# A change to a kernel

A Trainium2 kernel in raw Bass. Each change is traced through the code before it is run; then its result is given, and at the end why.

## The inputs

From the reference program:

~~~python
D_MODEL = 1024
BATCH = 1
SEQ = 1024
DEPTH = 1
DEC_BATCH = 8
DEC_SEQ = 8
PAST_LEN = 1024
PAGE_SIZE = 128
N_META = 16
EPS = 1e-6
ROPE_THETA = 10000.0
MLA_HEADS = 8
Q_LORA = 256
KV_LORA = 128
NOPE_DIM = 64
ROPE_DIM = 32
V_DIM = 64
MLA_SCALE = 1.0 / math.sqrt(NOPE_DIM + ROPE_DIM)
Q_BLOCK = 128
RET_HEADS = 8
RET_DK = 64
RET_DV = 64
RET_CHUNK = 128
MIX_WIDTH = MLA_HEADS * V_DIM + RET_HEADS * RET_DV
IN_WIDTH = Q_LORA + KV_LORA + ROPE_DIM + 3 * RET_HEADS * RET_DK + RET_HEADS * RET_DV
PEER_HEADS = 8
N_KEYS = 128
N_EXPERTS = N_KEYS * N_KEYS
PEER_KEY_DIM = 128
PEER_TOPK = 16
PEER_BLOCK = 128
kernel_name = 'hymba_mla_retention_peer_step'
_drawn_inputs = setup_inputs
def setup_inputs(seed: int = 0) -> dict:
    key = jax.random.key(seed)
    ks = jax.random.split(key, 24)
    n_pages = PAST_LEN // PAGE_SIZE
    n_used = DEC_BATCH * n_pages
    n_pool = (n_used * 5) // 4
    nrm = lambda k, shp, sc: jax.random.normal(k, shp, jnp.float32) * sc
    gain = lambda k, n: 1.0 + 0.02 * jax.random.normal(k, (DEPTH, n), jnp.float32)
    page_table = jax.random.permutation(ks[5], n_pool)[:n_used].astype(jnp.int32).reshape(DEC_BATCH, n_pages)
    return {
        'x_prompt': nrm(ks[0], (BATCH, SEQ, D_MODEL), 1.0),
        'x_sample': nrm(ks[1], (DEC_BATCH, DEC_SEQ, D_MODEL), 1.0),
        'cache_ckv': nrm(ks[2], (DEPTH, n_pool, PAGE_SIZE, KV_LORA), 1.0),
        'cache_krope': nrm(ks[3], (DEPTH, n_pool, PAGE_SIZE, ROPE_DIM), 1.0),
        'state_ret': nrm(ks[4], (DEPTH, DEC_BATCH, RET_HEADS, RET_DK, RET_DV), 0.1),
        'page_table': page_table,
        'meta_tokens': nrm(ks[6], (N_META, D_MODEL), 1.0),
        'g_mix': gain(ks[7], D_MODEL),
        'w_in': nrm(ks[8], (DEPTH, D_MODEL, IN_WIDTH), D_MODEL ** -0.5),
        'g_q': gain(ks[9], Q_LORA),
        'w_uq': nrm(ks[10], (DEPTH, Q_LORA, MLA_HEADS, NOPE_DIM + ROPE_DIM), Q_LORA ** -0.5),
        'g_kv': gain(ks[11], KV_LORA),
        'w_uk': nrm(ks[12], (DEPTH, KV_LORA, MLA_HEADS, NOPE_DIM), KV_LORA ** -0.5),
        'w_uv': nrm(ks[13], (DEPTH, KV_LORA, MLA_HEADS, V_DIM), KV_LORA ** -0.5),
        'w_out': nrm(ks[14], (DEPTH, MIX_WIDTH, D_MODEL), MIX_WIDTH ** -0.5),
        'g_ffn': gain(ks[15], D_MODEL),
        'w_query': nrm(ks[16], (DEPTH, D_MODEL, PEER_HEADS * PEER_KEY_DIM), D_MODEL ** -0.5),
        'sub_keys': nrm(ks[17], (DEPTH, PEER_HEADS, 2, N_KEYS, PEER_KEY_DIM // 2), (PEER_KEY_DIM // 2) ** -0.5),
        'u_experts': nrm(ks[18], (DEPTH, N_EXPERTS, D_MODEL), D_MODEL ** -0.5),
        'v_experts': nrm(ks[19], (DEPTH, N_EXPERTS, D_MODEL), 0.5),
        'g_final': 1.0 + 0.02 * jax.random.normal(ks[20], (D_MODEL,), jnp.float32),
    }
def setup_inputs(seed=0):
    import zlib
    import numpy as np
    out = dict(_drawn_inputs(seed))
    spreads = {}
    factors = {'g_q': 5.784, 'g_final': 2.935}
    for name, (base, spread) in spreads.items():
        noise = np.random.default_rng([zlib.crc32(name.encode()), seed]).standard_normal(out[name].shape)
        drawn = base * np.exp(spread * noise) if base else spread * noise
        out[name] = __import__('jax').numpy.asarray(drawn.astype(out[name].dtype))
    for name, factor in factors.items():
        out[name] = (out[name] * factor).astype(out[name].dtype)
    return out
~~~

## The kernel

This version passes the check below. Parts that the changes do not touch are left out, as marked.

~~~python
from collections import deque
from contextlib import ExitStack
import numpy as np
import concourse.bass as bass
from concourse import mybir
F32 = mybir.dt.float32
BF16 = mybir.dt.bfloat16
U32 = mybir.dt.uint32
U16 = mybir.dt.uint16
I32 = mybir.dt.int32
ACT = mybir.ActivationFunctionType
ALU = mybir.AluOpType
AX = mybir.AxisListType.X
P = 128
D = 1024
NCH = D // P
SEQ = 1024
N_META = 16
NTILE = SEQ // P
SMP = NTILE + 1
DEC_B, DEC_T = 8, 8
NSMP = DEC_B * DEC_T
H = 8
Q_LORA, KV, NOPE, ROPE, VD = 256, 128, 64, 32, 64
IN_W = Q_LORA + KV + ROPE + 4 * H * 64
C_KV, C_KR, C_RQ, C_RK, C_RV, C_RG = 256, 384, 416, 928, 1440, 1952
SCALE = (NOPE + ROPE) ** -0.5
EPS = 1e-6
PAGES = 8
NPOOL = 80
TOPK = 16
# ... lines 32 to 46 stand in the diff
KEPT = (1, 3, 4, 5, 6, 7)
# ... lines 48 to 59 stand in the diff
    INTO[_k] = (_c, _t)
PARTS = dict(prep=6, kv=5, q=6, att=37, ret=12, out=11, norm2=4, query=13, quart=6, ldx=1, ldw=1, top=20, meta=4, atts=68, rets=21, lda=1, ldb=1,
             ldc=25, lds=2, sts=16)
def tile_of(s):
    return min(s // P, NTILE) + 1
def last_slot(t):
    return P * t - 1 if t <= NTILE else NSLOT - 1
def on_dve(s):
    return s < P * NTILE and 3 <= s % P < 57 and s % P % 3 == 2
BY_PE = [s for s in range(NSLOT) if not on_dve(s)]
BY_DVE = [s for s in range(NSLOT) if on_dve(s)]
NTH = {s: i for q in (BY_PE, BY_DVE) for i, s in enumerate(q)}
def stage(st, t):
    n = len(ITEMS[t]) + 1 if st == "items" else PARTS[st]
    return [(st, t, k) for k in range(n)]
def mixed(a, b):
    out, j = [], 0
    for i, x in enumerate(a):
# ... lines 78 to 80 left out
            j += 1
    return out + b[j:]
def ring():
# ... lines 84 to 92 stand in the diff
        last[i] = s
    return homes
def pieces(t):
    return 4 if t == 1 else 2 if t < SMP else 1
def plan():
    turns = [[] for _ in range(NSLOT + LAG + 4)]
    def spread(items, lo, hi):
        for i, x in enumerate(items):
            turns[lo + i * (hi - lo) // len(items)].append(x)
    top = lambda t, piece: stage("top", 4 * t + piece)
    prep = lambda n: [x for j in range(len(PASSES[n])) for x in stage("prep", 4 * n + j)]
# ... lines 104 to 115 left out
    for n, at, end in ((1, 8, 164), (2, 182, 4 * P + 28)):
# ... lines 117 to 121 left out
        at = P * (t - 1)
# ... lines 123 to 131 left out
    at = P * (NTILE - 2)
# ... lines 133 to 148 left out
def build(nc, A, marks):
    new_marks, totals = {}, {}
    ctx = ExitStack()
    with ctx:
        def sb(name, shape, dt=F32):
            return ctx.enter_context(nc.sbuf_tensor(name, shape, dt))
# ... lines 155 to 173 left out
        pr = sb("pr", [P, IN_W])
# ... lines 175 to 177 left out
        scr = sb("scr", [P, 1152])
        ckvS = sb("ckvS", [P, KV])
        krS = sb("krS", [P, ROPE])
# ... lines 181 to 192 stand in the diff
        bpos = sb("bpos", [P, H, TOPK], U32)
        bposf = sb("bposf", [P, H, TOPK])
        ef = sb("ef", [P, H, TOPK])
        gd = sb("gd", [P, H, TOPK])
# ... lines 197 to 208 left out
        R = sb("R", [P, NR, D])
        PS = ctx.enter_context(nc.psum_tensor("PS", [P, 8 * 512], F32))
        prd = nc.dram_tensor("prd", (SMP * P, IN_W), F32).ap()
        def bank(b, lo=0, hi=512):
            return PS[:, 512 * b + lo:512 * b + hi]
# ... lines 214 to 217 left out
            return 4 * (h % 2) + h // 2
        def cross_at(h):
            return 512 * (h % 2) + 64 * (h // 2)
# ... lines 221 to 236 stand in the diff
        def ones(n):
            return krg[32 * n + 32:32 * n + 33, 512:512 + P]
        HOMES = ring()
        def home(s):
            return HOMES[s][0]
        def pair(s):
            return R[:, 2 * home(s):2 * home(s) + 2, :].rearrange("p a d -> p (a d)")
        def spent(c, s):
            return (dve_done, c.at("dve", f"x{s}")) if on_dve(s) else (pe_done, c.at("pe", f"v{s}"))
        def gate_of(s):
            t = tile_of(s)
            return gateS[:, s - P * NTILE:s - P * NTILE + 1] if t == SMP else gate[:, t % 2, s % P:s % P + 1]
# ... lines 249 to 256 stand in the diff
            return krS[:] if t else gd[:].rearrange("p h k -> p (h k)")[:, 0:ROPE]
        def source(t, lo, hi):
            if t:
                return pr[:, lo:hi]
            at = lo - 256 if lo < 512 else lo - 512
            return held[:, at:at + hi - lo]
        X_IN = {1: xb[:, 1, :], 0: SC[:, 0:D], 2: xb[:, 0, :]}
# ... lines 264 to 287 stand in the diff
            return R[:, m % 4, :] if t == 1 else wring[:, m % 3, :]
# ... lines 289 to 295 stand in the diff
             "pg", "cv0", "cv1", "gfin"]
        S = {n: ctx.enter_context(nc.semaphore(n + "_done" if n in ("dve", "act", "pe", "pool") else n)) for n in names}
        dve_done, act_done, pe_done, pool_done = S["dve"], S["act"], S["pe"], S["pool"]
# ... lines 299 to 301 left out
            def count(self, name=None, s=None, by=1):
                s = s or self.own
                totals[s] = totals.get(s, 0) + by
                if name is not None:
                    assert (s, name) not in new_marks, (s, name)
                    new_marks[(s, name)] = totals[s]
                return by
            def at(self, s, name):
                assert not marks or (s, name) in marks, (s, name)
                return marks.get((s, name), 1)
# ... lines 312 to 314 left out
        def run(steps, peer):
# ... lines 316 to 331 left out
            for g, items in enumerate(TURNS):
# ... lines 333 to 337 left out
        def _(e):
            c = Counter("sp")
            def dma(out, in_, s, name):
                e.dma_start(out, in_).then_inc(S[s], c.count(name, s, 16))
            x_rows = A["x_prompt"].rearrange("b t d -> (b t) d")
            dma(xb[:, 1, :], x_rows[0:P, :], "px0", "x0_0")
# ... lines 344 to 350 stand in the diff
            dma(trigs[:, 0, :], A["c_trig"][0:P, :], "trg0", "t0")
            dma(trigs[:, 1, :], A["c_trig"][P:2 * P, :], "trg1", "t1")
            dma(gkv[:], A["g_kv"].rearrange("o k -> (o k)").partition_broadcast(P), "early", "gkv")
            dma(w_uq[:], A["w_uq"].rearrange("o (c p) h d -> p (o c) (h d)", p=P), "ld_w", "w_uq")
            dma(ukT[:], A["t_uk"], "ld_w", "ukT")
# ... lines 356 to 362 stand in the diff
            dma(fold[:], A["c_fold"], "const", "fold")
            dma(iota[:], A["c_iota"], "const", "iota")
# ... lines 365 to 367 left out
            def prep(p, nj):
                n, j = nj // 4, nj % 4
                yield from p.to(0)
                if n == 0 and j == 2:
                    e.wait_ge(pe_done, c.at("pe", "xT0_0_1"))
                    dma(p_in(n, j), x_rows[P:2 * P, :], "px2", "x0_2")
            def ldx(p, n):
                yield from p.to(0)
# ... lines 376 to 383 stand in the diff
                if n == 1:
# ... lines 385 to 401 stand in the diff
                        dma(prd[P * t:P * t + P, lo:hi], place[:, 0:hi - lo], sem, f"{t}_{k}")
                    elif t == 0 and k in (KEPT[0], KEPT[-1]):
                        lo = WCH if k == KEPT[0] else WCH * KEPT[1]
                        e.wait_ge(act_done, c.at("act", f"P{n}_{i}"))
                        dma(prd[0:P, lo:hi], source(0, lo, hi), "pr0st", "pr0" if k == KEPT[-1] else None)
# ... lines 407 to 426 left out
            def lda(p, t):
# ... lines 428 to 432 left out
                dma(pr[:, 0:2 * WCH], prd[row:row + P, 0:2 * WCH], "pr", f"{t}")
                dma(trigs[:, t % 2, :], A["c_trig"][row:row + P, :], f"trg{t % 2}", f"t{t}")
            def parked(t, k):
                if t == SMP and k in KEPT:
                    e.wait_ge(S["pr0st"], c.at("pr0st", "pr0"))
                else:
                    stored(PARKED[k, t % SMP])
            def ldb(p, t):
                yield from p.to(0)
                for k in range(2, NWC):
                    parked(t, k)
                row = P * (t % SMP)
# ... lines 445 to 451 stand in the diff
                for a in range(2):
                    for b in range(DEC_B):
# ... lines 454 to 460 stand in the diff
                    for f in range(4):
                        yield from p.to(17 + 4 * b + f)
                        if b == 0 and f == 0:
                            e.wait_ge(S["pg"], c.at("pg", "pages"))
# ... lines 465 to 473 left out
            def load_cache(b, lo=0, hi=PAGES):
                for j in range(lo, hi):
                    i = PAGES * b + j
                    page = e.value_load(pgt[0:1, i:i + 1], min_val=0, max_val=NPOOL - 1)
                    dma(cachev[b % 2][:, P * j:P * j + P],
# ... lines 479 to 496 left out
            def load_w(t, m, p):
# ... lines 498 to 503 left out
                elif t == 1:
                    e.wait_ge(pe_done, c.at("pe", f"P0_{ITEMS[0].index((1, 2))}"))
                elif t == 2:
                    e.wait_ge(S["pr0st"], c.at("pr0st", "pr0"))
                    e.wait_ge(pe_done, c.at("pe", "meta su"))
                else:
                    e.wait_ge(pe_done, c.at("pe", f"used q{t - 1}_{NCH - 1}"))
# ... lines 511 to 560 left out
            def load_x(t):
                if t > 2:
                    e.wait_ge(S[f"y{t % 2}"], c.at(f"y{t % 2}", f"y{t - 2}"))
# ... lines 564 to 570 left out
            for s in ("kv_out", "y0", "y1", "st_out"):
                e.wait_ge(S[s], totals[s])
        @block.gpsimd
        def _(e):
# ... lines 575 to 581 left out
            def gather(dst, table, index, s, name):
                e.indirect_dma_start(dst, None, table, bass.IndirectOffsetOnAxis(ap=index, axis=0)).then_inc(
# ... lines 584 to 587 left out
            def peer(s):
# ... lines 589 to 591 left out
                if s < RN and home(s) < 2:
                    e.wait_ge(pe_done, c.at("pe", f"used q1_{home(s) + 2}"))
                elif s < RN:
                    e.wait_ge(pe_done, c.at("pe", f"P0_{max(i for i, x in enumerate(ITEMS[0]) if x[0] == home(s))}"))
                elif HOMES[s][1] is None:
                    e.wait_ge(pe_done, c.at("pe", f"P2_{len(ITEMS[2]) - 1}"))
# ... lines 598 to 606 left out
        def _(e):
            c = Counter("pe")
            mm = e.matmul
# ... lines 610 to 613 left out
            def prep(p, nj):
                n, j = nj // 4, nj % 4
                for f in range(2):
                    yield from p.to(2 + 2 * f)
                    if f == 0:
                        e.wait_ge(dve_done, c.at("dve", f"xn{n}_{j}"))
                        if n == 0 and j == 0:
                            e.wait_ge(S["ld_id"], c.at("ld_id", "gq"))
                        if n and j == 0:
                            e.wait_ge(act_done, c.at("act", f"P{n - 1}_{len(ITEMS[n - 1]) - 1}"))
# ... lines 624 to 627 left out
                    transposes(lambda k: p_xn(n, j)[:, 512 * f + P * k:512 * f + P * k + P], 4,
                               lambda k: p_turn(n, j, f)[:, P * k:P * k + P]).then_inc(pe_done, c.count(f"xT{n}_{j}_{f}"))
            def items(p, n):
# ... lines 631 to 637 stand in the diff
                    if i >= (1 if n else 2):
# ... lines 639 to 648 stand in the diff
                e.wait_ge(dve_done, c.at("dve", f"kv{t}"))
                if t == 1:
                    e.wait_ge(act_done, c.at("act", "kvT0"))
# ... lines 652 to 654 left out
                m = e.transpose(bank(5, P, 2 * P)[0:ROPE, :], kr_of(t), ident[:])
# ... lines 656 to 660 left out
            def meta(p, t):
# ... lines 662 to 664 left out
                for q in range(4):
                    m = mm(bank(5, P * q, P * q + P), ckvT[:, 144 + P * q:272 + P * q],
                           source(0, C_RV + P * q, C_RV + P * q + P), start=True, stop=True)
                m.then_inc(pe_done, c.count("meta su"))
            def q(p, t):
                yield from p.to(0)
                e.wait_ge(act_done, c.at("act", f"kvT{t}"))
                if t == 1:
                    e.wait_ge(S["ld_w"], c.at("ld_w", "w"))
# ... lines 674 to 684 left out
                transposes(lambda h: scr[:, 512 + ROPE * h:512 + ROPE * h + ROPE], H,
                           lambda h: two(6)[0:ROPE, P * h:P * h + P]).then_inc(pe_done, c.count(f"qrT{t}"))
# ... lines 687 to 693 left out
            def att(p, t):
# ... lines 695 to 707 left out
                for h in range(H):
                    yield from p.to(4 * h)
                    if h == 0:
                        e.wait_ge(act_done, c.at("act", f"qlat{t}"))
                        e.wait_ge(S["ckvr"], c.at("ckvr", f"{t}"))
                    else:
                        e.wait_ge(dve_done, c.at("dve", f"nb{t}_{h - 1}"))
                    for lo in range(0, n, 512):
                        hi = min(lo + 512, n)
                        mm(PS[:, S0 + lo:S0 + hi], B1[:, P * h:P * h + P], ckvT[:, lo:hi], start=True, stop=False)
                        m = mm(PS[:, S0 + lo:S0 + hi], T1[0:ROPE, P * h:P * h + P], krT[:, lo:hi], start=False, stop=True)
                    m.then_inc(pe_done, c.count(f"S{t}_{h}"))
# ... lines 720 to 772 left out
            def atts(p, t):
# ... lines 774 to 780 left out
                for b in range(DEC_B):
# ... lines 782 to 784 left out
                    else:
                        e.wait_ge(act_done, c.at("act", f"qlat{t}"))
                        e.wait_ge(S["ckvr"], c.at("ckvr", f"{t}"))
                    e.wait_ge(S[f"cv{b % 2}"], c.at(f"cv{b % 2}", f"k{b}7"))
                    transposes(lambda k: cachev[b % 2][:, P * k:P * k + P], 8,
                               lambda k: two(5)[:, P * k:P * k + P]).then_inc(pe_done, c.count(f"s kT{b}"))
                    transposes(lambda k: krc[b % 2][:, ROPE * k:ROPE * k + ROPE], 8,
                               lambda k: two(2)[0:ROPE, P * k:P * k + P]).then_inc(pe_done, c.count(f"s krT{b}"))
# ... lines 793 to 802 left out
                    mm(at, qr, krT[:, DEC_T * b:DEC_T * b + DEC_T], start=False, stop=True).then_inc(
# ... lines 804 to 817 left out
            def rets(p, t):
# ... lines 819 to 830 left out
                e.wait_ge(S["st_in"], c.at("st_in", f"s1{DEC_B - 1}"))
# ... lines 832 to 847 left out
            def out(p, t):
# ... lines 849 to 856 left out
                for k in range(NCH):
# ... lines 858 to 862 left out
                    e.wait_ge(S[f"w{m % w_bufs(t)}"], c.at(f"w{m % w_bufs(t)}", f"o{t}_{k}"))
# ... lines 864 to 867 left out
            def norm2(p, t):
                yield from p.to(0)
                e.wait_ge(dve_done, c.at("dve", f"res{t}"))
                if t == 1:
                    e.wait_ge(S["const"], c.at("const", "all"))
# ... lines 873 to 880 left out
            def query(p, t):
                for k in range(NCH):
# ... lines 883 to 887 left out
                    e.wait_ge(S[f"w{m % w_bufs(t)}"], c.at(f"w{m % w_bufs(t)}", f"q{t}_{k}"))
# ... lines 889 to 903 left out
            def quart(p, j):
# ... lines 905 to 909 left out
                e.wait_ge(S[f"w{2 * (j % 2)}"], c.at(f"w{2 * (j % 2)}", f"q1_{j}"))
# ... lines 911 to 926 left out
            def peer(g):
# ... lines 928 to 934 left out
                if s == 0:
                    e.wait_ge(act_done, c.at("act", f"P0_{len(ITEMS[0]) - 1}"))
# ... lines 937 to 944 left out
        def _(e):
# ... lines 946 to 949 left out
            def root(dst, ss, scale, name, eps=0):
                settle()
                act(dst, ss, ACT.Sqrt, bias=epsc[:, eps:eps + 1], scale=scale).then_inc(act_done, c.count(name))
            def prep(p, nj):
                n, j = nj // 4, nj % 4
                yield from p.to(0)
                e.wait_ge(S[f"px{j}"], c.at(f"px{j}", f"x{n}_{j}"))
                if n and j == 0:
# ... lines 958 to 975 stand in the diff
            def kv(p, t):
                yield from p.to(0)
                if t >= 2:
                    e.wait_ge(S["pr"], c.at("pr", f"{t}"))
                settle()
                if t:
                    act(scr[:, 0:Q_LORA], pr[:, 0:Q_LORA], ACT.Square, scale=Q_LORA ** -0.5,
                        accum_out=small[:, 2:3]).then_inc(act_done, c.count())
                act(scr[:, C_KV:C_KV + KV], source(t, C_KV, C_KV + KV), ACT.Square, scale=KV ** -0.5,
                    accum_out=small[:, 3:4]).then_inc(act_done, c.count())
# ... lines 986 to 993 left out
                if t == 0:
                    frm, dst = slice(NSMP, NSMP + N_META), slice(0, N_META)
                elif t == SMP:
                    e.wait_ge(pe_done, c.at("pe", f"S{NTILE}_{H - 1}"))
                    frm, dst = slice(0, NSMP), slice(0, NSMP)
                else:
                    frm, dst = slice(0, P), slice(N_META + P * (t - 1), N_META + P * t)
                act(ckvT[:, dst], bank(5, 0, P)[:, frm], ACT.Copy).then_inc(act_done, c.count())
                act(krT[:, dst], bank(5, P, 2 * P)[0:ROPE, frm], ACT.Copy).then_inc(act_done, c.count(f"kvT{t}" if t == 0 else None))
# ... lines 1003 to 1006 left out
            def q(p, t):
# ... lines 1008 to 1020 left out
                if t == SMP:
                    act(T1[0:ROPE, :].rearrange("p (t h) -> p h t", h=H),
                        two(6)[0:ROPE, :].rearrange("p (h t) -> p h t", h=H), ACT.Copy).then_inc(act_done, c.count())
                else:
                    act(T1[0:ROPE, :], two(6)[0:ROPE, :], ACT.Copy).then_inc(act_done, c.count())
                yield from p.to(5)
                e.wait_ge(pe_done, c.at("pe", f"qlat{t}"))
                dst = B1[:].rearrange("p (t q s) -> p s q t" if t == SMP else "p (q s t) -> p s q t", q=4, s=2)
                act(dst, two(2).rearrange("p (s q t) -> p s q t", s=2, q=4), ACT.Copy).then_inc(act_done, c.count(f"qlat{t}"))
            def att(p, t):
# ... lines 1031 to 1046 left out
                for h in range(H + 1):
# ... lines 1048 to 1053 left out
                    if h < H:
                        e.wait_ge(dve_done, c.at("dve", f"nb{t}_{h}"))
                        act(PP[:, 0:n], PP[:, 0:n], ACT.Exp, bias=small[:, 21:22], scale=SCALE,
                            accum_out=small[:, 48 + h:49 + h]).then_inc(act_done, c.count(f"p{t}_{h}"))
# ... lines 1058 to 1064 left out
            def squares(t, n):
                e.wait_ge(dve_done, c.at("dve", f"o{t}"))
                act(PP[0:n, 0:512], scr[0:n, 0:512], ACT.Square).then_inc(act_done, c.count())
# ... lines 1068 to 1078 left out
            def atts(p, t):
# ... lines 1080 to 1083 left out
                for b in range(DEC_B):
# ... lines 1085 to 1088 left out
                    act(kcT, two(5), ACT.Copy).then_inc(act_done, c.count(f"s kT{b}"))
                    yield from p.to(8 * b + 4)
                    e.wait_ge(dve_done, c.at("dve", f"s nb{b}"))
                    act(PP[0:64, 0:D + DEC_T], PP[0:64, 0:D + DEC_T], ACT.Exp, bias=small[0:64, 21:22], scale=SCALE,
                        accum_out=small[0:64, 22:23]).then_inc(act_done, c.count(f"s p{b}"))
# ... lines 1094 to 1126 left out
            def norm2(p, t):
                yield from p.to(0)
                e.wait_ge(dve_done, c.at("dve", f"res{t}"))
                act(scr[:, 0:D], xb[:, t % 2, :], ACT.Square, accum_out=small[:, 24:25]).then_inc(act_done, c.count())
# ... lines 1131 to 1134 left out
            def query(p, t):
                yield from p.to(8)
                e.wait_ge(pe_done, c.at("pe", f"used q{t}_{NCH - 1}"))
# ... lines 1138 to 1199 left out
        def _(e):
            c = Counter("dve")
            tt, ts, stt, red = e.tensor_tensor, e.tensor_scalar, e.scalar_tensor_tensor, e.tensor_reduce
# ... lines 1203 to 1241 left out
            def kv(p, t):
# ... lines 1243 to 1249 left out
                e.wait_ge(S[f"trg{t % 2}"], c.at(f"trg{t % 2}", f"t{t}"))
# ... lines 1251 to 1254 left out
                stt(ckv_of(t), source(t, C_KV, C_KV + KV), small[:, 5:6], gkv[:], ALU.mult, ALU.mult).then_inc(dve_done, c.count())
# ... lines 1256 to 1260 left out
            def meta(p, t):
                yield from p.to(0)
                e.wait_ge(S["const"], c.at("const", "all"))
                e.wait_ge(act_done, c.at("act", f"P0_{ITEMS[0].index((KEPT[-1], 0))}"))
# ... lines 1265 to 1268 left out
                tt(hv(ckvT[:, 144:656]), hv(ckvR[:, 256:768]), hb3(kdm[:]), ALU.mult).then_inc(dve_done, c.count("meta kd"))
# ... lines 1270 to 1279 left out
            def att(p, t):
                n = P * t + N_META
                for h in range(H):
                    yield from p.to(4 * h + 1)
                    e.wait_ge(pe_done, c.at("pe", f"S{t}_{h}"))
                    lo = NKEY - n
# ... lines 1286 to 1288 left out
                    ts(small[:, 21:22], small[:, 20:21], -SCALE, None, ALU.mult).then_inc(dve_done, c.count(f"nb{t}_{h}"))
# ... lines 1290 to 1292 left out
            def rotate_r(p, t):
                yield from p.to(0)
                e.wait_ge(pe_done, c.at("pe", f"lat{t}_{H - 1}" if t < SMP else "s mla"))
                if t > 1:
                    e.wait_ge(S["prb"], c.at("prb", f"{t}"))
# ... lines 1298 to 1301 left out
            def decayed(t):
                settle()
                tt(hv(scr[:, 512:1024]), hv(pr[:, C_RK:C_RK + 512]), hb3(kdecc), ALU.mult).then_inc(dve_done, c.count(f"kd{t}"))
            def masked(t):
                e.wait_ge(pe_done, c.at("pe", f"inner{t}"))
                tt(PP[:, 0:1024].rearrange("p (h i) -> p h i", h=H), two(2).rearrange("p (h i) -> p h i", h=H),
                   dmat[:], ALU.mult).then_inc(dve_done, c.count(f"innerT{t}"))
            def by_half(x):
                return x.rearrange("p (q s e) -> p s q e", q=4, s=2)
            def crossed(t, n):
                e.wait_ge(pe_done, c.at("pe", f"cross{t}"))
                for a in range(2):
                    src = bank(6 + a, 0, 256)[0:n, :].rearrange("p (q e) -> p q e", q=4)
                    f = crossc[0:n, :].rearrange("p (q s) -> p s q", s=2)[:, a, :].unsqueeze(2).to_broadcast([n, 4, 64])
                    tt(by_half(scr[0:n, 0:512])[:, a, :, :], src, f, ALU.mult).then_inc(dve_done, c.count())
# ... lines 1317 to 1320 left out
            def head_sums(t, n):
                e.wait_ge(act_done, c.at("act", f"tanh{t}"))
                red(small[0:n, 8:16], hv(PP[0:n, 0:512]), AX, ALU.add).then_inc(dve_done, c.count(f"hnss{t}"))
                stt(PP[0:n, 512:1024], PP[0:n, 512:1024], 1.0, pr[0:n, C_RG:C_RG + 512], ALU.add, ALU.mult).then_inc(
                    dve_done, c.count())
            def gated(t, n):
# ... lines 1327 to 1329 left out
                tt(hv(scr[0:n, 0:512]), hv(scr[0:n, 0:512]), hb3(small[:, 8:16], n), ALU.mult).then_inc(dve_done, c.count())
# ... lines 1331 to 1333 left out
                tt(hb[0:n, t % 2, 512:1024], scr[0:n, 0:512], PP[0:n, 512:1024], ALU.mult).then_inc(dve_done, c.count(f"ret{t}"))
            def ret(p, t):
# ... lines 1336 to 1342 left out
                tt(state[:], state[:], gchunk.unsqueeze(2).to_broadcast([P, 4, 64]), ALU.mult).then_inc(dve_done, c.count())
# ... lines 1344 to 1353 left out
            def atts(p, t):
                for b in range(DEC_B):
                    yield from p.to(8 * b + 1)
                    e.wait_ge(pe_done, c.at("pe", f"s krT{b}"))
                    e.tensor_copy(krcT, two(2)[0:ROPE, :]).then_inc(dve_done, c.count(f"s krT{b}"))
                    yield from p.to(8 * b + 3)
                    if b == 0:
                        e.wait_ge(S["late"], c.at("late", "all"))
                    e.wait_ge(pe_done, c.at("pe", f"s S{b}"))
# ... lines 1363 to 1366 left out
                    ts(small[0:64, 21:22], small[0:64, 20:21], -SCALE, None, ALU.mult).then_inc(dve_done, c.count(f"s nb{b}"))
# ... lines 1368 to 1371 left out
                    ts(PP[0:64, 0:n], PP[0:64, 0:n], small[0:64, 23:24], None, ALU.mult).then_inc(dve_done, c.count(f"s p{b}"))
            def rets(p, t):
                def begin(b):
                    if b >= 2:
                        e.wait_ge(pe_done, c.at("pe", f"s su{b - 2}"))
                    ts(kdb[:, 512 * (b % 2):512 * (b % 2) + 512], scr[:, 512:1024], onehot[:, b:b + 1], None,
                       ALU.mult).then_inc(dve_done, c.count(f"s kd{b}"))
                    tt(sst[:, b, :, :], sst[:, b, :, :], gchunk.unsqueeze(2).to_broadcast([P, 4, 64]),
                       ALU.mult).then_inc(dve_done, c.count())
                def add(b):
                    e.wait_ge(pe_done, c.at("pe", f"s su{b}"))
                    settle()
                    for a in range(2):
                        r = slice(64 * a, 64 * a + 64)
                        tt(sst[r, b, :, :], up(4 + b % 2, r, a), sst[r, b, :, :], ALU.add).then_inc(
# ... lines 1387 to 1409 left out
            def out(p, t):
                yield from p.to(10)
                e.wait_ge(pe_done, c.at("pe", f"used o{t}_{NCH - 1}"))
                if t > 2:
                    e.wait_ge(S[f"xb{t % 2}"], c.at(f"xb{t % 2}", f"x{t}"))
                tt(xb[:, t % 2, :], two(2), xb[:, t % 2, :], ALU.add).then_inc(dve_done, c.count(f"res{t}"))
            def norm2(p, t):
# ... lines 1417 to 1421 left out
                stt(hb[:, t % 2, :], xb[:, t % 2, :], small[:, 25:26], two(2), ALU.mult, ALU.mult).then_inc(
                    dve_done, c.count(f"h{t}"))
            def top(p, k):
                t, piece = k // 4, k % 4
                nh = H // max(pieces(t), 2)
                lo = nh * piece
# ... lines 1428 to 1434 left out
                def pair(x):
                    return x.rearrange("p (h s) k -> p h s k", s=2)[:, hs]
                def pair_sums(src, dst):
                    at = 0
                    for a in range(8):
                        w = TOPK // (a + 1)
                        tt(dst[:, hs, at:at + w], src[:, :, 0, a:a + 1].to_broadcast([P, nh, w]), src[:, :, 1, 0:w],
                           ALU.add).then_inc(dve_done, c.count())
                        at += w
                    tt(dst[:, hs, at:at + 8], src[:, :, 0, 8:16], src[:, :, 1, 0:1].to_broadcast([P, nh, 8]),
                       ALU.add).then_inc(dve_done, c.count())
# ... lines 1446 to 1462 left out
                yield from top16(lists, score, val, ival, 0)
                yield from p.to(5)
# ... lines 1465 to 1476 stand in the diff
                tt(gd[:, hs, :], best[:, hs, :], best[:, hs, 0:1].to_broadcast([P, nh, TOPK]), ALU.subtract).then_inc(
                    dve_done, c.count(f"gd{t}_{piece}"))
                e.tensor_copy(bposf[:, hs, :], bpos[:, hs, :]).then_inc(dve_done, c.count())
                for i, h in enumerate(heads):
                    yield from p.to(14 + i)
                    for k0 in range(0, TOPK, nk):
# ... lines 1483 to 1486 left out
                        tt(eq, eq, cnde[:, h, :].unsqueeze(1).to_broadcast([P, nk, NPAIR]), ALU.mult).then_inc(dve_done, c.count())
# ... lines 1488 to 1491 left out
                cols = slice(TOPK * lo, TOPK * (lo + nh))
# ... lines 1493 to 1500 left out
                tt((gate[:, t % 2, cols] if t < SMP else gateS[:]).rearrange("p (h k) -> p h k", k=TOPK), gd[:, hs, :],
                   gsum[:, hs].unsqueeze(2).to_broadcast([P, nh, TOPK]), ALU.mult).then_inc(dve_done, c.count())
            def peer(g):
                for t in range(1, SMP + 1):
# ... lines 1505 to 1508 left out
                    if g == last_slot(t) + LAG + 3:
# ... lines 1510 to 1512 left out
                        if t < SMP:
                            e.wait_ge(S["gfin"], c.at("gfin", f"g{t + 1}"))
                        stt(xb[:, t % 2, :], xb[:, t % 2, :], peerv[:, 1:2], gfin, ALU.mult, ALU.mult).then_inc(
                            dve_done, c.count(f"y{t}"))
                if g < NSLOT:
                    e.wait_ge(S[f"uv{home(g)}"], c.at(f"uv{home(g)}", f"u{g}"))
# ... lines 1519 to 1522 left out
                if 0 <= v < NSLOT and on_dve(v):
# ... lines 1524 to 1530 left out
                    stt(x, pair(v)[:, D:2 * D], wv[:, v % NW:v % NW + 1], x, ALU.mult, ALU.add).then_inc(
# ... lines 1532 to 1580 left out
    out.update(c_ident=np.eye(P, dtype=f), c_trig=trig, c_kdm=(out["c_row0"][:, 17:25] * out["c_row0"][:, 8:9]).astype(f),
               c_fold=(r[:, None] % 64 == r[None, :] % 64).astype(f),
               c_iota=np.broadcast_to(np.arange(NPAIR, dtype=f), (P, NPAIR)).copy(),
               c_mask=upper(mask), c_new=upper(new))
    return out
_INS = ["x_prompt", "x_sample", "cache_ckv", "cache_krope", "state_ret", "page_table", "meta_tokens", "w_uq", "g_kv", "w_uv", "w_out", "g_ffn", "w_query", "g_final"]
_OUTS = dict(o_yp=(SEQ, D), o_ys=(NSMP, D), o_ckv_p=(SEQ + N_META, KV), o_kr_p=(SEQ + N_META, ROPE),
             o_ckv_s=(NSMP, KV), o_kr_s=(NSMP, ROPE), o_rp=(H, 64, 64), o_rs=(DEC_B, H, 64, 64))
def kernel(**inputs):
# ... lines 1590 to 1592 left out
    from concourse.bass_utils import run_bass_kernel_spmd as _run
    arrays = {n: _np.ascontiguousarray(inputs[n]) for n in _INS}
    arrays["t_uk"] = _np.ascontiguousarray(
# ... lines 1596 to 1602 stand in the diff
        _np.asarray(inputs["sub_keys"])[0].transpose(1, 3, 0, 2).reshape(P, H, P))
    arrays["t_gcol"] = _np.ascontiguousarray(_np.concatenate(
        [_np.asarray(inputs["g_mix"]).reshape(NCH, P), _np.asarray(inputs["g_q"]).reshape(2, P)]).T)
# ... lines 1606 to 1614 left out
    return (got["o_yp"].reshape(1, SEQ, D), got["o_ys"].reshape(DEC_B, DEC_T, D),
            got["o_ckv_p"].reshape(1, 1, SEQ + N_META, KV), got["o_kr_p"].reshape(1, 1, SEQ + N_META, ROPE),
            got["o_ckv_s"].reshape(1, DEC_B, DEC_T, KV), got["o_kr_s"].reshape(1, DEC_B, DEC_T, ROPE),
            got["o_rp"].reshape(1, 1, H, 64, 64), got["o_rs"].reshape(1, DEC_B, H, 64, 64))
~~~

## The check

Each version is built for the chip and then run in the instruction-level simulator with its race detector on. The run must end, and the outputs must be finite and agree with the reference within bounds. A version can fail by a data race, a semaphore race, a deadlock, NaN or inf, wrong values, a read of memory that it has not written, or a refusal by the build. The simulator fills memory that was never written with NaN and refuses most reads of bytes that still belong to an earlier tile.

## Change 1, to the kernel above

~~~diff
--- before.py
+++ after.py
@@ -32,15 +32,18 @@
 NEG = -3.0e38
 NKEY = SEQ + N_META
 LAG = 2
-RN = 8
+RN = 9
 AUX = 2 * RN
-NR = AUX + 7
+NR = AUX + 5
+SAUX = NR - 7
 DR = 4
 NW = 16
 WIDE = 4 * P + 38, 6 * P + 8
 NSLOT = NTILE * P + NSMP
 WCH = 256
 NWC = -(-IN_W // WCH)
+SUB = WCH // 2
+NSUB = -(-IN_W // SUB)
 PAIRS = [(a, b) for a in range(TOPK) for b in range(TOPK) if (a + 1) * (b + 1) <= TOPK]
 NPAIR = len(PAIRS)
 PASSES = [[1, 0, 2], [3, 4, 5], [6, 7, 8]]
@@ -48,12 +51,12 @@
 ITEMS = [
     [(0, 1), (1, 1), (1, 0)] + [(c, t) for c in range(2, NWC) for t in (1, 0) if t or c in KEPT] +
     [(0, 0), (0, 2), (1, 2), (2, 0), (2, 2)] + [(c, t) for c in range(3, NWC) for t in (0, 2) if t or c not in KEPT]]
-ITEMS += [[(c, t) for c in range(NWC) for t in q] for q in PASSES[1:]]
 PARKED = {}
-for _n, _q in enumerate(ITEMS):
+for _q in [ITEMS[0]] + [[(c, t) for c in range(NWC) for t in q] for q in PASSES[1:]]:
     for _c, _t in _q:
         if _t != 1 and not (_t == 0 and _c in KEPT):
             PARKED[_c, _t] = len(PARKED)
+ITEMS += [[(u, t) for u in range(NSUB) for t in q] for q in PASSES[1:]]
 FIRST_SHELVES = sum(x in PARKED for x in ITEMS[0])
 INTO = {}
 for (_c, _t), _k in PARKED.items():
@@ -84,9 +87,9 @@
     free, homes, last = deque((i + 2) % RN for i in range(RN)), [], {}
     for s in range(NSLOT):
         if s == WIDE[0]:
-            free.extendleft(range(RN, RN + 3))
+            free.extendleft(range(RN, RN + 2))
         if s == WIDE[1]:
-            free = deque(i for i in free if i < RN)
+            free = deque(i for i in free if 2 * i < SAUX)
         i = free.popleft()
         free.append(i)
         homes.append((i, last.get(i)))
@@ -181,12 +184,11 @@
         small = sb("small", [P, 64])
         latT = sb("latT", [P, P])
         wring = sb("wring", [P, 3, D])
-        stg = sb("stg", [P, 2, WCH])
+        stg = sb("stg", [P, 3, WCH])
         pst = sb("pst", [P, 8])
         SC = sb("SC", [P, 2 * D])
         val = sb("val", [P, 2 * H, TOPK])
         ival = sb("ival", [P, 2 * H, TOPK], U32)
-        fval = sb("fval", [P, 2 * H, TOPK])
         cnd = sb("cnd", [P, H, NPAIR])
         cnde = sb("cnde", [P, H, NPAIR])
         best = sb("best", [P, H, TOPK])
@@ -221,16 +223,17 @@
         krT = krg[0:ROPE, :]
         gq = gcol[:, NCH:NCH + 2]
         onehot, crossc, kdecc, gchunk = rowc[:, 0:9], rowc[:, 9:17], rowc[:, 17:25], rowc[:, 25:29]
+        fval = ival[:].bitcast(F32)
         mask = mask16[:].bitcast(BF16)
         held = wring[:, 0:2, :].rearrange("p a d -> p (a d)")
         gfin = wring[:, 2, :]
-        sst = R[:, AUX:AUX + 2, :].rearrange("p a (b c e) -> p (a b) c e", b=4, c=4)
-        cachev = [R[:, AUX + 2, :], R[:, AUX + 3, :]]
-        kcT = R[:, AUX + 4, :]
-        kdb = R[:, AUX + 4, :]
-        krcT = R[0:ROPE, AUX + 5, :]
-        krc = [R[:, AUX + 6, 0:256], R[:, AUX + 6, 256:512]]
-        latS = R[:, AUX + 6, 512:1024]
+        sst = R[:, SAUX:SAUX + 2, :].rearrange("p a (b c e) -> p (a b) c e", b=4, c=4)
+        cachev = [R[:, SAUX + 2, :], R[:, SAUX + 3, :]]
+        kcT = R[:, SAUX + 4, :]
+        kdb = R[:, SAUX + 4, :]
+        krcT = R[0:ROPE, SAUX + 5, :]
+        krc = [R[:, SAUX + 6, 0:256], R[:, SAUX + 6, 256:512]]
+        latS = R[:, SAUX + 6, 512:1024]
         pgt = stg[0:1, 0, 0:DEC_B * PAGES].bitcast(I32)
         def gffn_half(n):
             return krg[32 * n + 32:32 * n + 33, 0:512]
@@ -249,8 +252,9 @@
         def shelf(at):
             if at < FIRST_SHELVES:
                 lo = WCH * (at % 4)
-                return R[:, AUX + 6, lo:lo + WCH], f"ps{at % 4}", at - 4 if at >= 4 else None
-            return stg[:, at % 2, :], f"ps{at % 2}", at - 2 if at - 2 >= FIRST_SHELVES else None
+                return R[:, NR - 1, lo:lo + WCH], f"ps{at % 4}", at - 4 if at >= 4 else None
+            j = (at - FIRST_SHELVES) % 3
+            return stg[:, j, :], f"ps{j}", at - 3 if at - 3 >= FIRST_SHELVES else None
         def ckv_of(t):
             return ckvS[:] if t else best[:].rearrange("p h k -> p (h k)")
         def kr_of(t):
@@ -264,24 +268,33 @@
         X_N = {1: xb[:, 0, :], 0: SC[:, 0:D], 2: SC[:, D:2 * D]}
         X_T = {1: hb[:, 0, :], 0: R[:, 21, :], 2: R[:, 20, :]}
         def p_in(n, j):
-            return R[:, AUX + 3 + j, :] if n else X_IN[PASSES[0][j]]
+            return R[:, AUX + j, :] if n else X_IN[PASSES[0][j]]
         def p_xn(n, j):
-            return R[:, AUX + 3 + j, :] if n else X_N[PASSES[0][j]]
+            return R[:, AUX + j, :] if n else X_N[PASSES[0][j]]
         def p_xT(n, j):
             return R[:, AUX + j, :] if n else X_T[PASSES[0][j]]
-        def p_cols(c):
-            return WCH * c, min(WCH * c + WCH, IN_W)
-        def p_chunk(n, c):
-            i = AUX + 3 + 2 * (c % 2) if n else 2 * c
-            lo, hi = p_cols(c)
-            return R[:, i:i + 2, :].rearrange("p a d -> p (a d)")[:, 0:NCH * (hi - lo)].rearrange("p (c n) -> p c n", c=NCH)
-        def w_rows(c):
-            lo, hi = p_cols(c)
-            return A["t_win"][:, NCH * lo:NCH * hi].rearrange("p (c n) -> p c n", c=NCH)
+        def p_cols(n, c):
+            w = SUB if n else WCH
+            return w * c, min(w * c + w, IN_W)
+        def p_rows(n, c):
+            return R[:, AUX + 3 + c % 2, :] if n else R[:, 2 * c:2 * c + 2, :].rearrange("p a d -> p (a d)")
+        def p_squares(n, j):
+            return R[:, AUX + 3, :] if n else X_T[PASSES[0][j]]
+        def w_slabs(n, c):
+            lo, hi = p_cols(n, c)
+            w = p_rows(n, c)
+            if n or hi - lo == WCH:
+                return [(0, hi - lo, [w[:, 0:NCH * (hi - lo)].rearrange("p (c n) -> p c n", c=NCH)[:, q, :] if n else
+                                      w.rearrange("p (h c n) -> p h c n", h=2, c=NCH)[:, :, q, :] for q in range(NCH)])]
+            return [(a, b, [w[:, NCH * a + (b - a) * q:NCH * a + (b - a) * q + b - a] for q in range(NCH)])
+                    for a, b in ((0, SUB), (SUB, hi - lo))]
+        def load_chunk(e, n, c, s, count):
+            lo, hi = p_cols(n, c)
+            e.dma_start(p_rows(n, c)[:, 0:NCH * (hi - lo)], A["t_win"][:, NCH * lo:NCH * hi]).then_inc(s, count)
         def p_turn(n, j, f):
             return bank(4) if n or j == 2 else bank(2 * j + f)
         def p_bank(n, i):
-            return bank(4) if n else bank(i % 2)
+            return bank(4, 0, SUB) if n else bank(i % 2, 0, WCH)
         def w_bufs(t):
             return 4 if t == 1 else 3
         def w_buf(t, m):
@@ -289,7 +302,7 @@
         def w_quarter(j):
             i = 2 * (j % 2)
             return R[:, i:i + 2, :].rearrange("p a d -> p (a d)").rearrange("p (c n) -> p c n", c=NCH)
-        names = ["dve", "act", "pe", "pool"] + [f"uv{i}" for i in range(RN + 3)] + \
+        names = ["dve", "act", "pe", "pool"] + [f"uv{i}" for i in range(RN + 2)] + \
             ["w0", "w1", "w2", "w3", "px0", "px1", "px2"] + [f"wc{i}" for i in range(NWC)] + ["ps0", "ps1", "ps2", "ps3", "pr", "prb", "pr0st",
              "xb0", "xb1",
              "trg0", "trg1", "ld_id", "early", "const", "ld_w", "kv_out", "ckvr", "y0", "y1", "st_in", "st_out", "late",
@@ -344,7 +357,7 @@
             dma(ident[:], A["c_ident"], "ld_id", "i")
             dma(gcol[:], A["t_gcol"], "ld_id", "gq")
             for k in range(2):
-                dma(p_chunk(0, k), w_rows(k), f"wc{k}", f"P0_{k}")
+                load_chunk(e, 0, k, S[f"wc{k}"], c.count(f"P0_{k}", f"wc{k}", 16))
             e.wait_ge(pool_done, c.at("pool", "x cleared"))
             dma(SC[0:NSMP, 0:D], A["x_sample"].rearrange("b t d -> (b t) d"), "px1", "xs")
             dma(SC[NSMP:NSMP + N_META, 0:D], A["meta_tokens"], "px1", "x0_1")
@@ -356,7 +369,7 @@
             dma(mask16[:], A["c_mask"], "ld_w", "mask")
             dma(w_uv[:], A["w_uv"].rearrange("o c h d -> c (o h d)"), "ld_w", "w")
             for k in range(2, NWC):
-                dma(p_chunk(0, k), w_rows(k), f"wc{k}", f"P0_{k}")
+                load_chunk(e, 0, k, S[f"wc{k}"], c.count(f"P0_{k}", f"wc{k}", 16))
             dma(rowc[:], A["c_row1"], "const", "rowc")
             dma(dmat[:], A["c_dmat1"], "const", "dmat")
             dma(kdm[:], A["c_kdm"], "const", "kdm")
@@ -376,8 +389,6 @@
                 e.wait_ge(pe_done, c.at("pe", f"P{n - 1}_{len(ITEMS[n - 1]) - 1}"))
                 for j, t in enumerate(PASSES[n]):
                     dma(p_in(n, j), x_rows[P * (t - 1):P * t, :], f"px{j}", f"x{n}_{j}")
-            def load_chunk(n, k):
-                dma(p_chunk(n, k), w_rows(k), f"wc{k % 2}", f"P{n}_{k}")
             def ldw(p, n):
                 yield from p.to(0)
                 e.wait_ge(pe_done, c.at("pe", f"xT{n}_{len(PASSES[n]) - 1}_1"))
@@ -385,17 +396,21 @@
                     for at in range(FIRST_SHELVES - 4, FIRST_SHELVES):
                         stored(at)
                 for k in range(2):
-                    load_chunk(n, k)
+                    load_chunk(e, n, k, S[f"wc{k}"], c.count(f"P{n}_{k}", f"wc{k}", 16))
             def stored(at):
                 e.wait_ge(S[shelf(at)[1]], c.at(shelf(at)[1], f"{INTO[at][1]}_{INTO[at][0]}"))
             def items(p, n):
                 nt = len(PASSES[n])
                 for i, (k, t) in enumerate(ITEMS[n]):
                     yield from p.to(i + 1)
-                    if n and i % nt == nt - 1 and k + 2 < NWC:
+                    if n and i % nt == nt - 1 and k + 2 < NSUB:
                         e.wait_ge(pe_done, c.at("pe", f"P{n}_{i}"))
-                        load_chunk(n, k + 2)
-                    lo, hi = p_cols(k)
+                        load_chunk(e, n, k + 2, S[f"wc{k % 2}"], c.count(f"P{n}_{k + 2}", f"wc{k % 2}", 16))
+                    if n and k % 2 == 0:
+                        continue
+                    if n:
+                        k //= 2
+                    lo, hi = p_cols(0, k)
                     if (k, t) in PARKED:
                         e.wait_ge(act_done, c.at("act", f"P{n}_{i}"))
                         place, sem, _ = shelf(PARKED[k, t])
@@ -445,7 +460,7 @@
                 dma(pr[:, 2 * WCH:IN_W], prd[row:row + P, 2 * WCH:IN_W], "prb", f"{t}")
             def ldc(p, t):
                 yield from p.to(0)
-                wide = [s for s in range(NSLOT) if home(s) >= RN]
+                wide = [s for s in range(NSLOT) if 2 * home(s) + 1 >= SAUX]
                 for q in (BY_PE, BY_DVE):
                     e.wait_ge(*spent(c, max(s for s in wide if s in q)))
                 st_in = A["state_ret"].rearrange("o b (c a) d e -> (o a) d b c e", a=2)
@@ -454,7 +469,7 @@
                         yield from p.to(8 * a + b)
                         dma(sst[64 * a:64 * a + 64, b, :, :], st_in[a, :, b, :, :], "st_in", f"s{a}{b}")
                 yield from p.to(16)
-                for k in range(2):
+                for k in range(3):
                     stored(len(PARKED) - 1 - k)
                 dma(pgt, A["page_table"].rearrange("(o b) g -> o (b g)", o=1), "pg", "pages")
                 for b in range(2):
@@ -631,7 +646,7 @@
                 for i, (k, t) in enumerate(ITEMS[n]):
                     yield from p.to(i)
                     j = PASSES[n].index(t)
-                    lo, hi = p_cols(k)
+                    lo, hi = p_cols(n, k)
                     wc = f"wc{k % 2 if n else k}"
                     e.wait_ge(S[wc], c.at(wc, f"P{n}_{k}"))
                     e.wait_ge(dve_done, c.at("dve", f"xT{n}_{j}_1"))
@@ -639,10 +654,10 @@
                         e.wait_ge(act_done, c.at("act", f"P{n}_{i - (1 if n else 2)}"))
                     else:
                         e.wait_ge(dve_done, c.at("dve", f"xT{n}_{len(PASSES[n]) - 1 if n else 0}_1"))
-                    w = p_chunk(n, k)
-                    for q in range(NCH):
-                        m = mm(p_bank(n, i)[:, 0:hi - lo], p_xT(n, j)[:, P * q:P * q + P], w[:, q, :],
-                               start=q == 0, stop=q == NCH - 1)
+                    for a, b, w in w_slabs(n, k):
+                        for q in range(NCH):
+                            m = mm(p_bank(n, i)[:, a:b], p_xT(n, j)[:, P * q:P * q + P], w[q],
+                                   start=q == 0, stop=q == NCH - 1)
                     m.then_inc(pe_done, c.count(f"P{n}_{i}"))
             def kv(p, t):
                 yield from p.to(3)
@@ -958,18 +973,19 @@
                     e.wait_ge(pe_done, c.at("pe", f"P{n - 1}_{len(ITEMS[n - 1]) - 1}"))
                 if n == 0 and j == 0:
                     e.wait_ge(pool_done, c.at("pool", "eps"))
-                act(p_xT(n, j), p_in(n, j), ACT.Square, accum_out=pst[:, 2 * j:2 * j + 1]).then_inc(act_done, c.count())
+                act(p_squares(n, j), p_in(n, j), ACT.Square, accum_out=pst[:, 2 * j:2 * j + 1]).then_inc(act_done, c.count())
                 root(pst[:, 2 * j + 1:2 * j + 2], pst[:, 2 * j:2 * j + 1], 1.0 / D, f"xsq{n}_{j}")
             def items(p, n):
                 for i, (k, t) in enumerate(ITEMS[n]):
                     yield from p.to(i + 1)
-                    lo, hi = p_cols(k)
+                    lo, hi = p_cols(n, k)
                     e.wait_ge(pe_done, c.at("pe", f"P{n}_{i}"))
-                    if (k, t) in PARKED:
-                        place, sem, prior = shelf(PARKED[k, t])
+                    if n or (k, t) in PARKED:
+                        place, sem, prior = shelf(PARKED[k // 2 if n else k, t])
                         if prior is not None:
                             e.wait_ge(S[sem], c.at(sem, f"{INTO[prior][1]}_{INTO[prior][0]}"))
-                        dst = place[:, 0:hi - lo]
+                        at = SUB * (k % 2) if n else 0
+                        dst = place[:, at:at + hi - lo]
                     else:
                         dst = source(t, lo, hi)
                     act(dst, p_bank(n, i)[:, 0:hi - lo], ACT.Copy).then_inc(act_done, c.count(f"P{n}_{i}"))
@@ -1465,12 +1481,12 @@
                 settle()
                 e.tensor_copy(fval[:, 2 * lo:2 * lo + 2 * nh, :], ival[:, 2 * lo:2 * lo + 2 * nh, :]).then_inc(dve_done, c.count())
                 settle()
-                ts(pair(fval[:])[:, :, 0, :], pair(fval[:])[:, :, 0, :], 128.0, None, ALU.mult).then_inc(dve_done, c.count())
+                ts(pair(fval)[:, :, 0, :], pair(fval)[:, :, 0, :], 128.0, None, ALU.mult).then_inc(dve_done, c.count())
                 yield from p.to(6)
                 pair_sums(pair(val[:]), cnd)
                 yield from p.to(7)
                 settle()
-                pair_sums(pair(fval[:]), cnde)
+                pair_sums(pair(fval), cnde)
                 yield from top16(heads, lambda l: cnd[:, l, :], best, bpos, 8)
                 yield from p.to(13)
                 settle()
@@ -1596,7 +1612,7 @@
         _np.asarray(inputs["w_uk"])[0].reshape(KV, 4, 2, NOPE).transpose(2, 3, 1, 0).reshape(P, 4, KV))
     w_in = _np.asarray(inputs["w_in"])[0].reshape(NCH, P, IN_W)
     arrays["t_win"] = _np.ascontiguousarray(_np.concatenate(
-        [w_in[:, :, WCH * c:WCH * c + WCH].transpose(1, 0, 2).reshape(P, -1) for c in range(NWC)], axis=1))
+        [w_in[:, :, SUB * c:SUB * c + SUB].transpose(1, 0, 2).reshape(P, -1) for c in range(NSUB)], axis=1))
     arrays["t_uv"] = _np.ascontiguousarray(_np.concatenate(
         [_np.asarray(inputs["u_experts"])[0], _np.asarray(inputs["v_experts"])[0]], axis=1))
     arrays["t_keys"] = _np.ascontiguousarray(
~~~

### Trace

1. The hunks in order.
- Constants: `RN` 8→9, `AUX` 16→18, `NR` 23→23, new `SAUX` = 16, `SUB` = 128, `NSUB` = 20 (`IN_W` = 2464).
- `ITEMS[1]`, `ITEMS[2]` become 60 sub-chunk items. `PARKED` keeps 256-wide keys.
- `ring`: wide homes are 9, 10; `WIDE[1]` keeps homes below 8.
- `stg` has 3 slots; `fval` becomes a float view of `ival`.
- Sample buffers go to `SAUX`.
- `shelf`: first shelves in row 22, later ones rotate over 3.
- `p_in`, `p_xn`, `p_xT` share rows 18–20; new `p_rows`, `p_squares`, `w_slabs`, `load_chunk`; narrower `p_bank`.
- `names`: `uv0`–`uv10`.
- SP loads and `items`: one store per odd `k`.
- `ldc`: new `wide`; three `stored` waits.
- PE `items`: slabs. ACT: Square target, half-shelf copies.
- `top`: `fval`. Host: `t_win` in 128-column blocks.

2. Rows and space. Do the rows of `R` collide? Homes 0–8 take rows 0–17, passes 1 and 2 take rows 18–22, homes 9 and 10 take rows 18–21. Sample buffers take rows 16–22 as before. Home 8 (rows 16, 17) is in pass 0 the place of chunk 8, and `s < RN` waits on `max(... x[0] == home(s))`, which exists for chunk 8. `wide` now has `2*home+1 >= 16`, so homes 8–10 are drained before `ldc` writes. The semaphore count stays 11. SBUF changes by +1024 bytes (`stg`) and −1024 bytes (`fval`): zero.

3. Pass 0 weights. Does the layout match? A chunk of two 128-blocks is `(h c n)`, and `[:, :, q, :]` gives 2×128 columns into `bank(i % 2, 0, WCH)`. The step of `h` is 1024 elements inside the 23552-element row of `R`, so it stays in the tensor. Chunk 9 is columns 2304–2464: slabs (0,128) and (128,160), offsets 0 and 1024, matching host blocks 18 (128 wide) and 19 (32 wide). The second slab's `start=True` clears the bank's bits after the first group has ended. The Trainium skill, "PSUM — Partial Sum Buffer", states that this clears bits and not data, so columns 0–128 survive. Whether the builder accepts a 2×128 moving operand against a flat 256 output, the Trainium skill does not say.

4. Pass 1 order. `FIRST_SHELVES`: chunk-0/2 items for t=0 not in `KEPT` (0, 2, 8, 9) plus ten for t=2 give 14. `PARKED[c, t]` for pass 1 is 14 + 3c + j. Items run `(0,3),(0,4),(0,5),(1,3),…`, so three shelves are half filled together, and `j = (at-14) % 3` gives tile 3 slot 0, tile 4 slot 1, tile 5 slot 2. Store at odd `k`: `e.wait_ge(act_done, ... f"P{n}_{i}")`. The even half was copied three items earlier on the same counter, which that count includes. For u=18, 19: 128 columns at 0, 32 at 128, store `0:160`. All written.

5. Shelf reuse. Does a copy overwrite a shelf still being stored? `prior` = at−3 when ≥ 14. At u=2, t=3: at = 17, prior 14, semaphore `ps0`, name `3_0`, stored at i=3. ACT waits at i=6. Pass 2 begins at 44: slot 0, prior 41, also slot 0. For 14–16 `prior` is None and `stg` has no earlier printed writer. The semaphores `ps0`–`ps2` still carry pass-0 stores 10–13; `ldw` for n == 1 waits `stored(10..13)` and SP issues pass-1 stores after that, so counts stay unambiguous. `ldc` waits for 73, 72, 71, all three slots, before `pgt` lands in `stg[0:1, 0, ...]`. No cycle: SP at i=5 waits PE item 5, which needs ACT item 4, `xT1_2_1` and the load `P1_1` that SP issued before in `ldw`.

6. In-place transposes. `p_xT` now aliases `p_xn`. PE f=0 reads columns 0:512 into bank 4, the evacuation writes row columns 0:512, f=1 reads 512:1024: disjoint halves. The evacuation lines are left out. `ldx` waits `P{n-1}_{last}` on PE, which covers the reads of `X_T` rows 20, 21 and of chunk 9 in rows 18, 19.

7. `fval`. The copy converts `ival` to float over exactly the same elements, 4 bytes each, a full and not partial overlap. The Trainium skill, "VectorE: DVE Perf Modes", warns of partial overlap only. The next `top16` rewrite of `ival` follows on DVE in lines left out.

8. `p_squares` row 21, against earlier users. For n=1, row 21 was `X_T[0]`; ACT j=0 waits `P0_{last}` on PE, which closes that. For n=2 row 21 held even sub-chunks; the same wait closes it. Three Squares j=0,1,2 now write one row; between them `root` calls `settle()`, whose body is left out.

9. Row 21 against the later weight load. `ldw` writes sub-chunk 0 to `AUX + 3` after `xT{n}_2_1` on PE. That follows `xn{n}_2` on DVE, which needs the root of j=2, which follows `settle()` after the last Square. The chain depends on DVE prep lines left out, but the norm scale cannot exist earlier.

10. Row 22. Sub-chunk 1 goes to `AUX + 4` = 22 = `NR - 1`, the first shelves. `ldw` waits `stored(10..13)` for n == 1 before loading; these are the last users of quarters 2, 3, 0, 1, and each earlier store was waited through `prior`. Ordered. Reload of k+2 waits PE `P{n}_{i}` at `i % 3 == 2`, the last reader of that row. `wc0`/`wc1` have one load in flight each.

11. PSUM. Bank 4 columns 0:128: PE waits ACT `P{n}_{i-1}` before each item, and at i=0 waits DVE `xT{n}_2_1`. Same chain as before the change.

12. Ring. With 9 homes, s=0..8 use 2,3,…,8,0,1; all fall under `s < RN`. At `WIDE[0]` = 550 homes 9, 10 wait `P2_59` on PE, which covers rows 18–21: PE's last read follows every load and transpose there. At 776 the ring shrinks to homes 0–7. Reuse waits through `HOMES[s][1]` are left out. One question remains: home 8 overlaps rows 16, 17 with pass-0 chunk 8 and with `sst`, closed in step 2.

13. Schedule. `stage("items")` grows from 31 to 61 parts inside the same turn windows (8–164, 182–540). Tile 3's `lda` waits `parked(3, 0..1)`, at = 14, 17, on SP; if these turns fall before the store is issued by SP itself, SP would block on itself. The stores come at fractions 4/61 and 10/61 of the pass, against 1/31 and 4/31 before, slightly later; the last store sits at the end in both. The `plan` lines that place `lda` and `ldb` are left out.

14. Weighing. No printed line gives a certain fault. The riskiest access is the weight load into rows 21 and 22, which also serve as Square target and first shelves; it is closed by `e.wait_ge(pe_done, c.at("pe", f"xT{n}_{len(PASSES[n]) - 1}_1"))` and the `stored(at)` loop in `ldw`. Possible faults, in order: a builder refusal of the 3-D moving operand or of the in-place cast, a write-after-write report on row 21, a hang from the shifted schedule. The forecast is a pass.

Verdict before the run: it passes the check (chance of passing: 66 in 100).

### Result

The version passed the check. It also gave the right result on a Trainium2 chip.

## Why change 1 passed

A near version failed with a data race:

~~~text
PsumBankConflict: PSUM bank conflict (core 0): Activation READ(PS) and the earlier PE WRITE(PS) both use PSUM bank 4, partitions 0-31, and nothing orders them: the earlier instruction is PE instruction #666 and engine Activation is only synchronized with PE instructions through #656.
Prior Instruction I-7408 :  PE Matmult out=[dt.float32@PS_set+2176:[[4096, 128], [1, 128]]] in=[dt.float32@R_set+22400:[[23552, 128], [1, 128]], dt.float32@R_set+20352:[[23552, 128], [1, 128]]] start_tensor_calc=False stop_tensor_calc=True tile_size=(128, 128) tile_position=(0, 0)  update:S[pe_done]++1
[cut]
~~~

From that version to this one:

~~~diff
--- before.py
+++ after.py
@@ -295,5 +295,5 @@
             return bank(4) if n or j == 2 else bank(2 * j + f)
         def p_bank(n, i):
-            return bank(4, SUB * (i % 2), SUB * (i % 2) + SUB) if n else bank(i % 2, 0, WCH)
+            return bank(4, 0, SUB) if n else bank(i % 2, 0, WCH)
         def w_bufs(t):
             return 4 if t == 1 else 3
@@ -651,6 +651,6 @@
                     e.wait_ge(S[wc], c.at(wc, f"P{n}_{k}"))
                     e.wait_ge(dve_done, c.at("dve", f"xT{n}_{j}_1"))
-                    if i >= 2:
-                        e.wait_ge(act_done, c.at("act", f"P{n}_{i - 2}"))
+                    if i >= (1 if n else 2):
+                        e.wait_ge(act_done, c.at("act", f"P{n}_{i - (1 if n else 2)}"))
                     else:
                         e.wait_ge(dve_done, c.at("dve", f"xT{n}_{len(PASSES[n]) - 1 if n else 0}_1"))
~~~

The tightest place is PSUM bank 4 in passes 1 and 2, where each item now fills at most `SUB` = 128 of the bank's 512 columns. The kernel keeps `bank(4, 0, SUB)` for every item and keeps the PE wait `e.wait_ge(act_done, c.at("act", f"P{n}_{i - (1 if n else 2)}"))`, so the matmuls of item i start only after ScalarE has copied item i−1 out of the bank. That wait also stood in the kernel before the change.

The near version alternated `SUB * (i % 2)` inside bank 4 and waited only for item i−2. The message shows a write at `PS_set+2176` = 4·512 + 128, columns 128–256 of bank 4, an odd item, with `stop_tensor_calc=True`; its operands `R_set+22400` and `R_set+20352` are row 21 and row 19 of `R`, each at column 896 (q = 7). The unordered Activation read is likely the copy of the preceding item from columns 0–128.

The deciding rule is in the Trainium skill, "PSUM — Partial Sum Buffer": two engines on the same bank and quadrant collide even at different addresses, with an error status and wrong data. The message applies the same rule. The near version on a chip: not run.

The trace in hindsight. The forecast was right. Step 11 names the deciding wait on `P{n}_{i-1}`, but briefly and without the bank rule; step 14 ranked rows 21 and 22 as riskier. The counts of steps 4 and 12 hold by recount. Step 5 is false in one detail: of the pass-0 stores 10–13, store 11 counts on `ps3` (11 % 4 = 3), not on `ps0`–`ps2`; its conclusion stands. Steps 6, 7, 8, 9, 12 and 13 rested on left-out lines. The result settles the doubts over the 2×128 moving operand, the in-place `fval` cast, row 21 and the shifted schedule for these inputs.

To carry over. When a change narrows a matmul output to part of a PSUM bank, check that the PE wait still covers the reader's last access to that whole bank; two column ranges of one bank on the same partitions are not a double buffer.
